# A change to a kernel

A Trainium2 kernel in raw Bass. Each change is traced through the code before it is run; then its result is given, and at the end why.

## The inputs

From the reference program:

~~~python
D_MODEL = 1024
BATCH = 1
SEQ = 128
DEPTH = 2
DEC_BATCH = 1
DEC_SEQ = 256
PAST_LEN = 128
GRID_W = 64
N_EVEN = (DEPTH + 1) // 2
N_ODD = DEPTH // 2
NORM_EPS = 1e-6
ROPE_BASE = 10000.0
HA = 4
DKA = 128
DVA = 128
GLA_CHUNK = 16
HB = 4
DKB = 128
DVB = 128
MLSTM_CHUNK = 64
HQ_C = 8
HKV_C = 2
G_C = HQ_C // HKV_C
HD_C = 64
WINDOW = 128
BAND_BLOCK = 128
H_D = 8
D_CQ = 384
D_C = 256
NOPE = 64
ROPE = 32
VD = 64
Q_BLOCK = 128
D_FF = -(-8 * D_MODEL // (3 * 256)) * 256
MIX_EVEN = HA * DVA + HB * DVB
MIX_ODD = HQ_C * HD_C + H_D * VD
EVEN_SPLITS = (HA * DKA, HA * DKA, HA * DKA, HA * DVA, HA * DVA, HB * DKB, HB * DKB, HB * DVB, HB * DVB, 4 * HB)
ODD_SPLITS = (HQ_C * HD_C, HKV_C * HD_C, HKV_C * HD_C, D_CQ, D_C, ROPE)
P_EVEN = sum(EVEN_SPLITS)
P_ODD = sum(ODD_SPLITS)
F32 = jnp.float32
kernel_name = 'hybrid_diffusion_prefix_trunk_step'
~~~

The reference program's inputs, by name, type and shape:

~~~text
x_prompt: float32 [1, 128, 1024]
x_sample: float32 [1, 256, 1024]
state_hgrn: float32 [1, 1, 2, 4, 128, 128]
state_mlstm_c: float32 [1, 1, 2, 4, 128, 128]
state_mlstm_n: float32 [1, 1, 2, 4, 128]
state_mlstm_m: float32 [1, 1, 2, 4]
cache_swa_k: float32 [1, 1, 128, 2, 64]
cache_swa_v: float32 [1, 1, 128, 2, 64]
cache_mla_ckv: float32 [1, 1, 128, 256]
cache_mla_krope: float32 [1, 1, 128, 32]
c: float32 [1, 1024]
c_ctx: float32 [1024]
w_in_even: float32 [1, 1024, 4624]
hgrn_lower_bounds: float32 [2, 2, 512]
hgrn_norm_g: float32 [1, 128]
mlstm_gate_bias: float32 [1, 4, 4]
mlstm_norm_g: float32 [1, 128]
w_out_even: float32 [1, 1024, 1024]
w_in_odd: float32 [1, 1024, 1440]
swa_sink: float32 [1, 8]
mla_q_norm_g: float32 [1, 384]
mla_w_uq: float32 [1, 384, 768]
mla_kv_norm_g: float32 [1, 256]
mla_w_uk: float32 [1, 256, 512]
mla_w_uv: float32 [1, 256, 512]
w_out_odd: float32 [1, 1024, 1024]
ada_w: float32 [2, 1024, 6144]
ada_b: float32 [2, 6144]
norm1_g: float32 [2, 1024]
norm2_g: float32 [2, 1024]
ffn_w1: float32 [2, 1024, 2816]
ffn_w3: float32 [2, 1024, 2816]
ffn_w2: float32 [2, 2816, 1024]
final_norm_g: float32 [1024]
~~~

## The kernel

This version passes the check below. Parts that the changes do not touch are left out, as marked.

~~~python
from contextlib import ExitStack
import numpy as np
import concourse.bass as bass
from concourse import mybir
F32 = mybir.dt.float32
F32R = mybir.dt.float32r
BF16 = mybir.dt.bfloat16
I32 = mybir.dt.int32
ALU = mybir.AluOpType
ACT = mybir.ActivationFunctionType
AX = mybir.AxisListType
P = 128
D = 1024
DT = D // P
# ... lines 15 to 20 stand in the diff
FT = FF // P
# ... lines 22 to 25 left out
TK = T + P
BIG = 1e30
TURN_LAG, VALUE_LAG = 2, 3
PR = 3
LEVELS = [0, 1, 2, 4, 8, 16, 32, 64]
TURN_HEADS = {2: (0, 1), 3: (2, 3, 4), 5: (5,), 7: (6,)}
ROWS = {}
# ... lines 33 to 64 left out
        turn = np.zeros((d, d), np.float32)
# ... lines 66 to 95 left out
def ada_units(place):
    at = 0
    for name, n in ADA_PLACES.items():
        if name == place:
            return range(at, at + n)
# ... lines 101 to 106 stand in the diff
    add = lambda name, n, kt, cols, first=0: units.extend((name, first + i, kt, cols) for i in range(n))
    def ada(place, first=0, end=None):
# ... lines 109 to 152 left out
def build(nc, I, O):
    units = plan_units()
    RAW, SPLIT = 3, 2
    number = {(n, i): u for u, (n, i, _, _) in enumerate(units)}
    native = [n.startswith("ada") for n, _, _, _ in units]
    split_units = [u for u in range(len(units)) if not native[u]]
    split_index = {u: s for s, u in enumerate(split_units)}
    native_index = {u: s for s, u in enumerate(u for u in range(len(units)) if native[u])}
    ctx = ExitStack()
    with ctx:
# ... lines 163 to 166 left out
        X = sb("X", [P, DT, T])
        h_hi = sb("h_hi", [P, DT, T], F32R)
        h_lo = sb("h_lo", [P, DT, T], F32R)
# ... lines 170 to 177 left out
        mod = sb("mod", [P, 2, 48, 2])
        gain = sb("gain", [P, 4, DT, 2])
# ... lines 180 to 186 left out
        rstd = sb("rstd", [P, 2, T])
        ht = sb("ht", [P, 2, T])
        eps_col = sb("eps_col", [P, 1])
        neg_sink = sb("neg_sink", [P, 8])
        gates = sb("gates", [P, 178])
        def overlay(tensors):
            with ExitStack() as phase:
                return [phase.enter_context(nc.sbuf_tensor(n, s, dt)) for n, s, dt in tensors]
# ... lines 195 to 197 left out
        (q, PFSI, kf, kb, SF, PX, Qd, Kd, Am, S0, C0, va, vb, ga, E67, qm, km, tot, cols) = overlay(
            [("q", HB, F32), ("PFSI", [P, 2, H, T], F32)] + [(n, HB, F32) for n in ("kf", "kb", "SF", "PX", "Qd", "Kd")]
            + [("Am", [P, NCH, H, P], F32), ("S0", [P, 2, H, P], F32), ("C0", [P, 2, H, P + 1], F32),
               ("va", [P, NCH, 512], F32), ("vb", [P, NCH, H, P + 1], F32), ("ga", [P, NCH, 512], F32),
# ... lines 202 to 221 stand in the diff
        y_rstd = sq[:, 0, 0:NCH]
        def cst(name):
            a, k = CONSTS[name]
# ... lines 225 to 230 stand in the diff
        S1 = flat(q)[:, 0:1024].rearrange("p (d h v) -> p d h v", d=2, h=H)
        Sout = flat(PX)[:, 0:1024].rearrange("p (d h v) -> p d h v", d=2, h=H)
# ... lines 233 to 259 left out
        class Ring:
# ... lines 261 to 264 left out
            def fill(self, pe, key):
                m = self.at[key] = len(self.at)
                if m >= self.n:
                    pe.wait_ge(self.free[m % self.n], m // self.n)
                return self.places[self.banks[m % self.n]]
            def filled(self, eng, key):
                eng.wait_ge(self.done, self.at[key] + 1)
                return self.places[self.banks[self.at[key] % self.n]]
            def read(self, key):
                return self.free[self.at[key] % self.n]
            def was_read(self, eng, key):
                eng.wait_ge(self.read(key), self.at[key] // self.n + 1)
        dense = Ring("dense", [2, 0, 1])
        adas = Ring("ada", [3, 4])
        misc = Ring("misc", [5, 6, 7])
# ... lines 280 to 284 left out
        S = {}
        def signal(*names):
            for n in names:
                S[n] = sem(n)
        signal("raw_in0", "raw_in1", "raw_in2", "hi_ready", "lo_ready", "half_used")
# ... lines 290 to 296 stand in the diff
        signal("gates_log", "gates_ready", "gates_abs", "rows_m", "m_cols", "m_cols_exp", "A_ready", "k_in_ready", "h_done",
# ... lines 298 to 350 left out
        def _(pe):
            def weight(u, kt, k, c, n=P):
                at = units[u][3] * k + c
                return high(split_index[u])[:, at:at + n], low_part(split_index[u])[:, at:at + n]
            def three(out, terms, first=True, last=True):
                for j, (s_hi, s_lo, m_hi, m_lo) in enumerate(terms):
                    pe.matmul(out, s_hi, m_hi, start=first and j == 0, stop=False)
                    pe.matmul(out, s_hi, m_lo, start=False, stop=False)
                    mm = pe.matmul(out, s_lo, m_hi, start=False, stop=last and j == len(terms) - 1)
                return mm
# ... lines 361 to 368 left out
            def features(key, u, c, k_tiles=DT, x=(h_hi, h_lo), n=T):
                out = dense.fill(pe, key)[:, 0:n]
                for k in range(k_tiles):
                    unit_ready(u, k)
# ... lines 373 to 386 stand in the diff
                    release[u] = (dense.done, dense.at[keys[1]] + 1)
            def tokens(key, u, c, n, chunk, k_tiles=DT, x=(h_hi, h_lo), out=None, more=False, last=True):
                bk = dense.fill(pe, key) if out is None else out[0]
                at = 0 if out is None else out[1]
                terms = []
                for k in range(k_tiles):
                    w1, w2 = weight(u, k_tiles, k, c, n)
                    s = slice(chunk * P, chunk * P + P)
                    terms.append((x[0][:, k, s], x[1][:, k, s], w1, w2))
                for j, (s_hi, s_lo, m_hi, m_lo) in enumerate(terms):
                    unit_ready(u, j)
                    pe.matmul(bk[:, at:at + n], s_hi, m_hi, start=j == 0, stop=False)
                    pe.matmul(bk[:, at:at + n], s_hi, m_lo, start=False, stop=False)
                    mm = pe.matmul(bk[:, at:at + n], s_lo, m_hi, start=False, stop=j == k_tiles - 1)
                if last:
                    mm.then_inc(dense.done, 1)
                    release[u] = (dense.done, dense.at[key] + 1)
                return bk
# ... lines 405 to 424 left out
            def turn(ring, key, parts):
                bk = ring.fill(pe, key)
                for at, src in parts:
                    rows, cols = src.shape
                    tr = pe.transpose(bk[0:cols, at:at + rows], src, const[0:rows, 0:rows])
                tr.then_inc(ring.done, 1)
# ... lines 431 to 459 left out
            def modulation(place, first=0, end=None, between=None):
                for n in ada_units(place)[first:end]:
                    u = number[(f"ada{n // 24}", n % 24)]
                    pe.wait_ge(raw_in[u % RAW], raw_need[u])
                    mm = strips(ada_bank(n), n % 4, raw[u % RAW][:, 0:2048].rearrange("p (k n) -> p k n", k=2))
                    if n % 4 < 3:
                        mark(mm, ("ada", n))
                        release[u] = (S["half_used"], marks[("ada", n)])
                    else:
                        mm.then_inc(adas.done, 1)
                        release[u] = (adas.done, adas.at[("ada", n // 4)] + 1)
                        columns_to(n // 4)
                    if between is not None:
                        between()
                        between = None
            def stat(n):
                out = misc.fill(pe, ("stat", n))
                for i in range(2):
                    pe.wait_ge(S["sq_ready"], 2 * n + i + 1)
                    mm = pe.matmul(out[:, 0:T], ones, sq[:, i, :], start=i == 0, stop=i == 1)
                mm.then_inc(misc.done, 1)
# ... lines 481 to 483 left out
            def first_outputs(l, ready, first=0, end=DT):
                first_features([("out", l, m) for m in range(2)], number[(f"out{l}", 0)], ready, first, end)
# ... lines 486 to 497 stand in the diff
                        columns_to(first_vada if l == 0 else 12)
                    if l == 0 and f in vada_at_up:
                        columns_to(first_vada + vada_at_up[f] + 1)
                for m in range(DT):
                    out = dense.fill(pe, ("down", l, m))[:, 0:T]
                    for half in range(2):
                        u = number[(f"down{l}", 2 * m + half)]
                        for k in range(11):
                            unit_ready(u, k)
# ... lines 507 to 513 stand in the diff
                            release[u] = (S["half_used"], marks[("half", l, m)])
# ... lines 515 to 702 left out
            modulation("mlstm_norm")
            first_outputs(0, 8, 6, DT)
# ... lines 705 to 715 stand in the diff
            def square_sums(key, k_tiles, n0, first, end, out):
                for k in range(first, end):
                    pe.wait_ge(S["cq_sq"], n0 + k + 1)
                    mm = pe.matmul(out[:, 0:T], ones, sq[:, k % 2, :], start=k == 0, stop=k == k_tiles - 1)
                    if k < k_tiles - 1:
# ... lines 721 to 757 stand in the diff
            modulation("cq")
# ... lines 759 to 860 left out
            for tile in dict.fromkeys(job_tile):
# ... lines 862 to 868 stand in the diff
# ... lines 869 to 954 left out
        def _(act):
            own = [0]
            split_at = [0]
            def step(ins):
                own[0] += 1
                ins.then_inc(S["act_own"], 1)
                act.wait_ge(S["act_own"], own[0])
            def split_to(end):
                while split_at[0] < min(end, len(split_units)):
                    s = split_at[0]
                    u = split_units[s]
                    n = units[u][2] * units[u][3]
                    act.wait_ge(raw_in[u % RAW], raw_need[u])
                    if s in former:
                        act.wait_ge(*release[split_units[former[s]]])
                    act.activation(high(s)[:, 0:n], raw[u % RAW][:, 0:n], ACT.Copy)\
                        .then_inc(S["hi_ready"], 1)
                    split_at[0] += 1
# ... lines 973 to 975 left out
            def end_of(name, n):
                return split_index[number[(name, n - 1)]] + 1
            def evacuate(ring, key, dst, src, func=ACT.Copy, **kw):
                bk = ring.filled(act, key)
# ... lines 980 to 1001 stand in the diff
# ... lines 1002 to 1006 left out
                    r, at = n % 4 * 2, D * (p % 6)
# ... lines 1008 to 1025 stand in the diff
                        act.dma_start(y_g, I["final_norm_g"].partition_broadcast(P)).then_inc(S["g_in"], 16)
                for m in range(DT):
                    if l == 0:
                        fetch_vada(("down", m))
# ... lines 1030 to 1037 stand in the diff
                src = {1: lambda: a.rearrange("(r e) -> r e", e=P),
# ... lines 1039 to 1047 left out
            act.activation(cond[:, :, 0:2], bk[:, 0:2 * DT].rearrange("p (c k) -> p k c", c=2), ACT.Silu)\
                .then_inc(misc.read("cond"), 1)
# ... lines 1050 to 1057 left out
            for c in range(NCH):
                for g in range(2):
# ... lines 1060 to 1066 stand in the diff
            act.dma_start(const[:, 2 * P:NCONST], I["shape_constants"][:, 2 * P:NCONST]).then_inc(S["rest_in"], 16)
            for j in range(12):
# ... lines 1069 to 1071 left out
                dst, f = ((q, ACT.Silu), (PF, ACT.Sigmoid), (SI, ACT.Sigmoid))[j // 4]
                act.activation(dst[:, h, :], bk[:, 0:T], f).then_inc(dense.read(("in0", j)), 1)
# ... lines 1074 to 1204 left out
            evacuate(mix, "n_out", n_out, lambda b: b[0:8, 0:P])
            head_high(2 * H - 1)
# ... lines 1207 to 1218 stand in the diff
            cache += [(cin_r[:, i, :], I["cache_mla_krope"].rearrange("b n t e -> (b n t) e")) for i in range(4)]
            adas.filled(act, ("ada", first_vada + VADA // 4 - 1))
# ... lines 1221 to 1227 stand in the diff
                m = act.activation(band_r[:, t, :], cst(f"band{t}"), ACT.Copy)
# ... lines 1229 to 1238 stand in the diff
                bk = misc.filled(act, key)
                act.activation(rstd[:, i, :], bk[:, 0:T], ACT.Ln, bias=eps_col[:, :], scale=1.0 / (k_tiles * P))\
                    .then_inc(misc.read(key), 1)
            def root_of(i):
                misc.was_read(act, low_rank[i][0])
                act.activation(rstd[:, i, :], rstd[:, i, :], ACT.Exp, scale=-0.5).then_inc(S["cq_rstd"], 1)
# ... lines 1245 to 1255 left out
            take(("ckv", 1), ckvf[:, 1, :])
# ... lines 1257 to 1263 stand in the diff
            root_of(1)
            for k in range(5):
                act.wait_ge(S["cq_t"], k + 1)
                dst, src = (cq_hi[:, k, :], cqf[:, k, :]) if k < 3 else (ckv_hi[:, k - 3, 0:T], ckvf[:, k - 3, :])
                act.activation(dst, src, ACT.Copy).then_inc(S["cqhi"], 1)
# ... lines 1269 to 1272 left out
            for j in range(2, 4):
# ... lines 1274 to 1280 stand in the diff
            act.activation(ckv_hi[:, :, T:TK], bk[:, 2 * P:512].rearrange("p (k t) -> p k t", k=2), ACT.Copy)\
# ... lines 1282 to 1296 left out
            act.activation(out_r[:], bk[:, 3 * P:3 * P + 32], ACT.Copy).then_inc(misc.read(("ctx_cache",)), 1)
# ... lines 1298 to 1302 left out
            for n in range(len(jobs) + VALUE_LAG):
# ... lines 1304 to 1316 left out
                if n < len(jobs):
# ... lines 1318 to 1324 left out
                    for x in range(2):
                        for i in range(len(pairs)):
                            c = x * len(pairs) + i
                            e = act.activation(pr_[:, 384 * x + i * nk:384 * x + (i + 1) * nk],
                                               both[:, 512 * x + i * nk:512 * x + (i + 1) * nk], ACT.Exp,
                                               scale=scale, bias=s_[:, 1, c:c + 1], accum_out=s_[:, 2, c:c + 1])
                    if kind == "swa":
                        e = act.activation(s_[:, 3, 0:nh], s_[:, 3, 0:nh], ACT.Exp)
                    e.then_inc(score.read(("s", n)), 1)
                m = n - VALUE_LAG
                if m >= 0 and ends[m][1]:
                    bk = pvs.filled(act, ("pv", job_tile[m]))
                    act.activation(mix_part(h_hi, job_tile[m]), mix_bank(bk, job_tile[m]), ACT.Copy)\
# ... lines 1338 to 1347 stand in the diff
            act.wait_ge(S["y_rstd_ready"], 1)
# ... lines 1349 to 1357 left out
        def _(dve):
# ... lines 1359 to 1361 left out
            def step(ins):
                own[0] += 1
                ins.then_inc(S["dve_own"], 1)
                dve.wait_ge(S["dve_own"], own[0])
            biases_made = [0]
            def biases_to(end):
                while biases_made[0] < end:
# ... lines 1369 to 1371 left out
                    dve.tensor_tensor(mod[:, l, t:t + 8, :].rearrange("p (g j) c -> p j g c", j=2),
# ... lines 1373 to 1375 left out
                                      ALU.add).then_inc(adas.read(("mod", p)), 1)
                    adas.was_read(dve, ("mod", p))
                    biases_made[0] += 1
            def take_rows(p):
# ... lines 1380 to 1382 left out
                dve.tensor_copy(ada_row[:, p % 2, :], bk[:, 0:256]).then_inc(adas.read(("ada", p)), 1)
                biases_to(p)
            def modulation(place, first=0, end=None):
                for n in ada_units(place)[first:end]:
                    if n % 4 == 3:
                        take_rows(n // 4)
            def gains(n):
                l, k = n // 2, 1 + 3 * (n % 2)
# ... lines 1391 to 1417 stand in the diff
                elif m < DT - 1:
                    step(dve.tensor_tensor(sq[:, 1, :], X[:, m, :], X[:, m, :], ALU.mult))
                    ins = dve.tensor_tensor(sq[:, 0, :], sq[:, 0, :], sq[:, 1, :], ALU.add)
                    if m < DT - 2:
                        step(ins)
                    else:
                        ins.then_inc(S["sq_ready"], 1)
                        dve.wait_ge(S["sq_ready"], 2 * n + 1)
                else:
                    dve.tensor_tensor(sq[:, 1, :], X[:, m, :], X[:, m, :], ALU.mult).then_inc(S["sq_ready"], 1)
            def take_y(m):
# ... lines 1429 to 1432 left out
                dve.tensor_tensor(y_tok[:, :, f], bk[:, 0:T].rearrange("p (c e) -> p c e", c=NCH),
                                  y_g[:, f].unsqueeze(1).to_broadcast([P, NCH, P]), ALU.mult)\
                    .then_inc(misc.read(("y", m)), 1)
            def residual(key, n, l, m, k):
                bk = dense.filled(dve, key)
                for c, a, b in ((1, 0, TC), (0, TC, T)):
                    ins = dve.scalar_tensor_tensor(X[:, m, a:b], bk[:, a:b], mod[:, l, 8 * k + m, c:c + 1],
                                                   X[:, m, a:b], ALU.mult, ALU.add)
                ins.then_inc(dense.read(key), 1)
                dense.was_read(dve, key)
                add_squares(n, m)
# ... lines 1444 to 1460 stand in the diff
                        if f in vada_at_up:
                            biases_to(first_vada + vada_at_up[f] + 1)
                    if f == 1:
                        biases_to(first_vada if l == 0 else 12)
                low_u(FT - 1)
                if l == 0:
# ... lines 1467 to 1472 stand in the diff
                        take_rows(first_vada + VADA_AT_DOWN[m] // 4)
                    if l == 0 and m in vada_at_down:
                        biases_to(first_vada + vada_at_down[m] + 1)
            dve.memset(eps_col[:, :], EPS).then_inc(S["dve_own"], 1)
# ... lines 1477 to 1479 left out
            for c in range(NCH):
                for g in range(2):
                    bk = dense.filled(dve, ("x", c, g))
                    dve.tensor_copy(X[:, 4 * g:4 * g + 4, c * P:(c + 1) * P],
                                    bk[:, :].rearrange("p (j t) -> p j t", j=4)).then_inc(dense.read(("x", c, g)), 1)
            bk = misc.filled(dve, "vec")
            dve.tensor_copy(vec[:, :], bk[:, 0:NROWS]).then_inc(misc.read("vec"), 1)
            bk = misc.filled(dve, "ada_b")
            dve.tensor_copy(ada_b_col[:, :], bk[:, 0:96]).then_inc(misc.read("ada_b"), 1)
            bk = misc.filled(dve, "rowb")
            dve.tensor_copy(rowb[:, :], bk[:, 0:32]).then_inc(misc.read("rowb"), 1)
# ... lines 1491 to 1495 left out
                add_squares(0, m)
# ... lines 1497 to 1503 stand in the diff
            dve.tensor_tensor(bound_exp[:, 1, :], b1, bound_exp[:, 2, :], ALU.subtract).then_inc(S["bounds_ready"], 1)
# ... lines 1505 to 1711 left out
# ... lines 1712 to 1730 stand in the diff
                    .then_inc(misc.read(("rot", i)), 1)
# ... lines 1732 to 1744 stand in the diff
                    dve.tensor_tensor(cq_lo[:, k, :], cqf[:, k, :], cq_hi[:, k, :].bitcast(F32), ALU.subtract)\
                        .then_inc(S["cq_ready"], 1)
# ... lines 1747 to 1756 stand in the diff
            dve.tensor_tensor(ckv_lo[:, :, T:TK], bk[:, 2 * P:512].rearrange("p (k t) -> p k t", k=2),
                              ckv_hi[:, :, T:TK].bitcast(F32), ALU.subtract).then_inc(misc.read(("cache",)), 1)
            rope(6)
            rope(7)
            for n in range(len(jobs) + VALUE_LAG):
                if n < len(jobs):
                    kind, part, pairs, t, k0, nk = jobs[n]
                    scale = 64 ** -0.5 if kind == "swa" else 96 ** -0.5
# ... lines 1765 to 1778 left out
                if 1 <= n <= len(jobs):
# ... lines 1780 to 1786 left out
                    for x in range(2):
                        for i in range(np_):
                            c = x * np_ + i
                            p = pr[:, (n - 1) % PR, 384 * x + i * nk:384 * x + (i + 1) * nk]
                            ins = dve.tensor_scalar(p, p, s_[:, 4, c:c + 1], None, ALU.mult)
                    ins.then_inc(S["p_ready"], 1)
                if n >= VALUE_LAG and ends[n - VALUE_LAG][1]:
                    tile = job_tile[n - VALUE_LAG]
                    dve.wait_ge(S["pv_hi"], list(dict.fromkeys(job_tile)).index(tile) + 1)
                    bk = pvs.filled(dve, ("pv", tile))
                    dve.tensor_tensor(mix_part(h_lo, tile), mix_bank(bk, tile), mix_part(h_hi, tile).bitcast(F32),
# ... lines 1798 to 1805 stand in the diff
# ... lines 1806 to 1818 left out
def kernel(**inputs):
# ... lines 1820 to 1822 left out
    arrays, I, O = {}, {}, []
    for name in _INS + ["shape_constants"]:
        a = np.ascontiguousarray(inputs[name] if name in inputs else shape_constants())
        arrays[f"in_{name}"] = a
        I[name] = nc.dram_tensor(f"in_{name}", a.shape, mybir.dt.from_np(a.dtype), kind="ExternalInput").ap()
# ... lines 1828 to 1832 left out
~~~

## The check

Each version is built for the chip and then run in the instruction-level simulator with its race detector on. The run must end, and the outputs must be finite and agree with the reference within bounds. A version can fail by a data race, a semaphore race, a deadlock, NaN or inf, wrong values, a read of memory that it has not written, or a refusal by the build. The simulator fills memory that was never written with NaN and refuses most reads of bytes that still belong to an earlier tile.

## Change 1, to the kernel above

~~~diff
--- before.py
+++ after.py
@@ -15,6 +15,7 @@
 TC = 128
 TL = 256
 T = TC + TL
+TS, TX = T + 2, 400
 NCH = T // P
 H = 4
 FF = 2816
@@ -101,6 +102,8 @@
         at += n
     raise KeyError(place)
 OUT1_SPLITS = (13, 15)
+IN1_TAKES = [("cq", 0), ("cq", 1), ("cq", 2), ("ckv", 0), ("ckv", 1), ("kr",),
+             ("qc", 0), ("qc", 1), ("qc", 2), ("qc", 3), ("kc",), ("vc",)]
 SEAM_UNITS = (("up0", 0), ("in1", 3), ("up1", 0))
 def plan_units():
     units = []
@@ -202,20 +205,27 @@
                ("E67", [P, 2, 512], F32), ("qm", HB, F32), ("km", HB, F32), ("tot", [P, 2, H], F32),
                ("cols", [P, 40], F32)])
         PF, SI = PFSI[:, 0], PFSI[:, 1]
-        (const_odd, qc, kT, vt, cqf, ckvf, cq_hi, cq_lo, ckv_hi, ckv_lo, kr4, qn, qr, kn, vm, krr, rt, pr, pT,
-         cin_k, cin_c, cin_r, ident_r, band_r, out_k, out_c, out_r, st) = overlay([
+        (const_odd, qc, kT, vt, cqf, ckvf, cq_hi, cq_lo, ckv_hi, ckv_lo, kr4, krr, rt, cin_k, cin_c, cin_r,
+         ident_r, band_r, out_k, out_c, out_r, st, xt, vcT, qn, qr, kn, vm, pr, pT) = overlay([
             ("const_odd", [P, NALL - NCONST], F32), ("qc", [P, 4, T], F32), ("kT", [P, TK], F32), ("vt", [P, 4, P], F32), ("cqf", [P, 3, T], F32),
             ("ckvf", [P, 2, T], F32), ("cq_hi", [P, 3, T], F32R), ("cq_lo", [P, 3, T], F32R),
             ("ckv_hi", [P, 2, TK], F32R), ("ckv_lo", [P, 2, TK], F32R), ("kr4", [P, TK], F32),
-            ("qn", [P, 4, T], F32), ("qr", [P, 2, T], F32), ("kn", [P, 4, TK], F32), ("vm", [P, 4, 512], F32),
-            ("krr", [P, T], F32), ("rt", [P, 2, TL], F32), ("pr", [P, PR, 768], F32), ("pT", [P, 2, 768], F32),
+            ("krr", [P, T], F32), ("rt", [P, 2, TL], F32),
             ("cin_k", [P, P], F32), ("cin_c", [P, 256], F32), ("cin_r", [P, 4, 32], F32),
             ("ident_r", [P, P], BF16), ("band_r", [P, 2, P], BF16),
-            ("out_k", [P, P], F32), ("out_c", [P, 256], F32), ("out_r", [P, 32], F32), ("st", [P, PR, 5, 4], F32)])
+            ("out_k", [P, P], F32), ("out_c", [P, 256], F32), ("out_r", [P, 32], F32), ("st", [P, PR, 5, 4], F32),
+            ("xt", [P, 2, TX], F32), ("vcT", [P, T], F32),
+            ("qn", [P, 4, T], F32), ("qr", [P, 2, T], F32), ("kn", [P, 4, TK], F32), ("vm", [P, 4, 512], F32),
+            ("pr", [P, PR, 768], F32), ("pT", [P, 2, 768], F32)])
         _, x_hi, x_lo = overlay([("below", [P, 22848], F32), ("x_hi", [P, 2048], F32R), ("x_lo", [P, 2048], F32R)])
-        u_hi, u_lo, sa, uf, vada_raw = overlay([
-            ("u_hi", [P, FT, T], F32R), ("u_lo", [P, FT, T], F32R), ("sa", [P, 2, T], F32), ("uf", [P, 2, T], F32),
-            ("vada_raw", [P, 2, 2048], F32)])
+        u_hi_end, u_lo_end, vada_raw, sa, uf, xg_hi, xg_lo = overlay([
+            ("u_hi_end", [P, FT - DT, T], F32R), ("u_lo_end", [P, FT - DT, T], F32R), ("vada_raw", [P, 2, 2048], F32),
+            ("sa", [P, 2, TX], F32), ("uf", [P, 2, TX], F32),
+            ("xg_hi", [P, DT, TX], F32R), ("xg_lo", [P, DT, TX], F32R)])
+        def u_hi(f):
+            return h_hi[:, f, :] if f < DT else u_hi_end[:, f - DT, :]
+        def u_lo(f):
+            return h_lo[:, f, :] if f < DT else u_lo_end[:, f - DT, :]
         y_all = vada_raw[:].rearrange("p a b -> p (a b)")
         y_tok = y_all[:, 0:NCH * D].rearrange("p (c e) -> p c e", c=NCH)
         y_g = y_all[:, NCH * D:NCH * D + D]
@@ -225,6 +235,7 @@
             return const[:, a:a + k] if a < NCONST else const_odd[:, a - NCONST:a - NCONST + k]
         ident, ones = cst("ident"), cst("ones")
         flat = lambda t: t[:].rearrange("p a b -> p (a b)")
+        rs = flat(ht)[:, 0:TS]
         kt4 = [flat(kf)[:, 0:512], flat(kf)[:, 512:1024], flat(kf)[:, 1024:1536], flat(q)[:, 1024:1536]]
         token_heads = lambda ap: ap.rearrange("p (c h v) -> p c h v", c=NCH, h=H)
         ob = flat(kb).rearrange("p (c e) -> p c e", c=NCH)
@@ -290,7 +301,7 @@
         signal("cond_clear", "const_in", "c_in", "rest_in", "rows_in", "adab_in", "small_in", "m0_in", "x_in", "state_in", "c0_in", "cache_in", "odd_in")
         signal("bounds_exp", "vada_half")
         signal("sq_ready", "rstd_ready", "ht_ready", "hhi_ready", "h_ready")
-        signal("uhi_ready", "u_ready")
+        signal("uhi_ready", "u_ready", "silu_ready", "uf_ready", "taken")
         signal("pe_own", "dve_own", "act_own")
         signal("bounds_ready", "level_ready", "kfin_ready", "qi_ready",
                "s_out")
@@ -373,14 +384,14 @@
                     mm = three(out, [(*weight(u, k_tiles, k, c), x[0][:, k, 0:n], x[1][:, k, 0:n])], k == 0, k == k_tiles - 1)
                 mm.then_inc(dense.done, 1)
                 release[u] = (dense.done, dense.at[key] + 1)
-            def first_features(keys, u, ready, first=0, end=DT):
+            def first_features(keys, u, ready, first=0, end=DT, x=(h_hi, h_lo), n=T):
                 if first == 0:
-                    first_outs[:] = [dense.fill(pe, key)[:, 0:T] for key in keys]
+                    first_outs[:] = [dense.fill(pe, key)[:, 0:n] for key in keys]
                 for k in range(first, end):
                     unit_ready(u, k)
                     pe.wait_ge(S["h_ready"], ready + k + 1)
                     for i, out in enumerate(first_outs):
-                        mm = three(out, [(*weight(u, DT, k, i * P), h_hi[:, k, :], h_lo[:, k, :])], k == 0, k == DT - 1)
+                        mm = three(out, [(*weight(u, DT, k, i * P), x[0][:, k, 0:n], x[1][:, k, 0:n])], k == 0, k == DT - 1)
                         if k == DT - 1:
                             mm.then_inc(dense.done, 1)
                 if end == DT:
@@ -486,12 +497,18 @@
             def out_projection(l):
                 for m in range(2, DT):
                     features(("out", l, m), number[(f"out{l}", m // 2)], m % 2 * P)
+            def normed_features(keys, u, ready, n):
+                first_features(keys, u, ready, 0, 4, (xg_hi, xg_lo), TS)
+                stat(n)
+                first_features(keys, u, ready, 4, DT, (xg_hi, xg_lo), TS)
+            def normed(key, u, c):
+                features(key, u, c, x=(xg_hi, xg_lo), n=TS)
             def ffn(l, ready):
-                first_features([("gate", l, 0), ("up", l, 0)], number[(f"up{l}", 0)], ready)
+                normed_features([("gate", l, 0), ("up", l, 0)], number[(f"up{l}", 0)], ready, 2 * l + 1)
                 for f in range(1, FT):
                     u = number[(f"up{l}", f)]
-                    features(("gate", l, f), u, 0)
-                    features(("up", l, f), u, P)
+                    normed(("gate", l, f), u, 0)
+                    normed(("up", l, f), u, P)
                     if l == 0 and f in VADA_AT_UP:
                         vada_step(VADA_AT_UP[f])
                     if f == 1:
@@ -507,7 +524,7 @@
                             f = 11 * half + k
                             if m == 0:
                                 pe.wait_ge(S["u_ready"], FT * l + f + 1)
-                            mm = three(out, [(*weight(u, 11, k, 0), u_hi[:, f, :], u_lo[:, f, :])],
+                            mm = three(out, [(*weight(u, 11, k, 0), u_hi(f), u_lo(f))],
                                        f == 0, f == FT - 1)
                         if half == 0:
                             mark(mm, ("half", l, m))
@@ -705,11 +722,13 @@
             for key in list(mix.at)[-4:]:
                 mix.was_read(pe, key)
             out_projection(0)
-            modulation("norm1", between=lambda: stat(1))
+            modulation("norm1")
             ffn(0, 16)
-            modulation("norm2", between=lambda: stat(2))
+            modulation("norm2")
             in1 = lambda i: number[("in1", i)]
             turn_s, turn_m = cst("swa_turn"), cst("mla_turn")
+            def was_taken(key):
+                pe.wait_ge(S["taken"], IN1_TAKES.index(key) + 1)
             def rotate(key, matrix, src):
                 out = misc.fill(pe, key)
                 pe.matmul(out[:, 0:TL], matrix, src, start=True, stop=True).then_inc(misc.done, 1)
@@ -721,37 +740,37 @@
                         mark(mm, (key, k))
                     else:
                         mm.then_inc(misc.done, 1)
-            first_features([("cq", 0), ("cq", 1)], in1(3), 24)
-            features(("cq", 2), in1(4), 0)
-            features(("ckv", 0), in1(4), P)
+            normed_features([("cq", 0), ("cq", 1)], in1(3), 24, 2)
+            normed(("cq", 2), in1(4), 0)
+            normed(("ckv", 0), in1(4), P)
             cq_sums = misc.fill(pe, "cq_norm")
             square_sums("cq_norm", 3, 0, 0, 2, cq_sums)
-            features(("ckv", 1), in1(5), 0)
+            normed(("ckv", 1), in1(5), 0)
             square_sums("cq_norm", 3, 0, 2, 3, cq_sums)
-            features(("kr",), in1(5), 32)
-            features(("qc", 0), in1(0), 0)
+            normed(("kr",), in1(5), 32)
+            normed(("qc", 0), in1(0), 0)
             square_sums("ckv_norm", 2, 3, 0, 2, misc.fill(pe, "ckv_norm"))
-            features(("qc", 1), in1(0), P)
+            normed(("qc", 1), in1(0), P)
             pe.wait_ge(S["odd_in"], 16)
-            dense.was_read(pe, ("kr",))
+            was_taken(("kr",))
             out = misc.fill(pe, ("rep",))
             pe.matmul(out[:, 0:T], cst("rep")[96:128, :], krr[96:128, :], start=True, stop=True).then_inc(misc.done, 1)
             for j in range(2, 4):
-                features(("qc", j), in1(1), j % 2 * P)
-                dense.was_read(pe, ("qc", j - 2))
+                normed(("qc", j), in1(1), j % 2 * P)
+                was_taken(("qc", j - 2))
                 rotate(("rot", j - 2), turn_s, qc[:, j - 2, P:T])
-            features(("kc",), in1(2), 0)
-            dense.was_read(pe, ("qc", 2))
+            normed(("kc",), in1(2), 0)
+            was_taken(("qc", 2))
             rotate(("rot", 2), turn_s, qc[:, 2, P:T])
-            bk = None
-            for c in range(NCH):
-                bk = tokens(("vc",), in1(2), P, P, c, out=None if c == 0 else (bk, P * c), last=c == 2)
-            dense.was_read(pe, ("qc", 3))
+            normed(("vc",), in1(2), P)
+            was_taken(("qc", 3))
             rotate(("rot", 3), turn_s, qc[:, 3, P:T])
-            dense.was_read(pe, ("kc",))
+            was_taken(("kc",))
             rotate(("rot", 4), turn_s, kT[:, P:T])
             misc.was_read(pe, ("rep",))
             rotate(("rot", 5), turn_m, kr4[:, P:T])
+            was_taken(("vc",))
+            turn(misc, ("vc_turned",), [(c * P, vcT[:, c * P:(c + 1) * P]) for c in range(NCH)])
             pe.wait_ge(S["cache_in"], 16 * 7)
             turn(misc, ("cache",), [(0, cin_k[:]), (P, cin_r[:].rearrange("p a b -> p (a b)")),
                                     (2 * P, cin_c[:, 0:P]), (3 * P, cin_c[:, P:2 * P])])
@@ -862,7 +881,6 @@
                 pvs.was_read(pe, ("pv", tile))
             first_outputs(1, 16)
             out_projection(1)
-            stat(3)
             ffn(1, 32)
             turn_y(DT - 1)
             out = misc.fill(pe, "y_stat")
@@ -980,22 +998,38 @@
                 act.activation(dst, src(bk), func, **kw).then_inc(ring.read(key), 1)
             def square(src, i):
                 act.activation(sq[:, i % 2, :], src, ACT.Square).then_inc(S["cq_sq"], 1)
-            def norm(n, base):
+            def root(n, out):
                 bk = misc.filled(act, ("stat", n))
-                act.activation(rstd[:, 0, :], bk[:, 0:T], ACT.Ln, bias=eps_col[:, :], scale=1.0 / D)\
+                act.activation(out, bk[:, 0:T], ACT.Ln, bias=eps_col[:, :], scale=1.0 / D)\
                     .then_inc(misc.read(("stat", n)), 1)
                 misc.was_read(act, ("stat", n))
-                act.activation(rstd[:, 0, :], rstd[:, 0, :], ACT.Exp, scale=-0.5).then_inc(S["rstd_ready"], 1)
-                if n < 4:
-                    l, k = n // 2, 3 * (n % 2)
-                    for m in range(DT):
-                        act.wait_ge(S["ht_ready"], base + m + 1)
-                        for c, a, b in ((1, 0, TC), (0, TC, T)):
-                            ins = act.activation(h_hi[:, m, a:b], ht[:, m % 2, a:b], ACT.Identity,
-                                                 bias=mod[:, l, 8 * k + m, c:c + 1])
-                        ins.then_inc(S["hhi_ready"], 1)
+                act.activation(out, out, ACT.Exp, scale=-0.5).then_inc(S["rstd_ready"], 1)
+            def first_norm():
+                root(0, rstd[:, 0, :])
+                for m in range(DT):
+                    act.wait_ge(S["ht_ready"], m + 1)
+                    for c, a, b in ((1, 0, TC), (0, TC, T)):
+                        ins = act.activation(h_hi[:, m, a:b], ht[:, m % 2, a:b], ACT.Identity,
+                                             bias=mod[:, 0, m, c:c + 1])
+                    ins.then_inc(S["hhi_ready"], 1)
+            def gained(key, n, m):
+                dense.was_read(act, key)
+                for c, a, b in ((1, 0, TC), (0, TC, T)):
+                    ins = act.activation(xg_hi[:, m, a:b], X[:, m, a:b], ACT.Copy, scale=gain[:, n, m, c:c + 1])
+                ins.then_inc(S["hhi_ready"], 1)
             def out_projection(l, n):
+                split_to(split_index[number[(f"out{l}", 2)]] + 1)
+                gained(("out", l, 0), n, 0)
+                gained(("out", l, 1), n, 1)
+                split_to(split_index[number[(f"up{l}", 0)]] + 1)
+                gained(("out", l, 2), n, 2)
+                split_to(split_index[number[(f"out{l}", 3)]] + 1)
+                gained(("out", l, 3), n, 3)
+                gained(("out", l, 4), n, 4)
                 split_to(split_index[number[(f"up{l}", 1)]] + 1)
+                for m in range(5, DT):
+                    gained(("out", l, m), n, m)
+                root(n, rs[:, 0:T])
             def fetch_vada(step_key):
                 if step_key in fetch_at:
                     n = fetch_at[step_key]
@@ -1008,18 +1042,18 @@
                     act.dma_start(vada_raw[:, n % 2, :].rearrange("p (k n) -> p k n", k=2),
                                   I["ada_w"][p // 6].rearrange("(k p) n -> p k n", p=P)[:, r:r + 2, at:at + D])\
                         .then_inc(vada_in[n % 2], 16)
-            def ffn(l, n):
-                end = end_of(f"up{l}", FT)
+            def ffn(l):
                 for f in range(FT):
                     ahead(f"up{l}", f)
                     if l == 0:
                         fetch_vada(("up", f))
-                    bk = dense.filled(act, ("gate", l, f))
-                    if f >= 2:
-                        dense.was_read(act, ("up", l, f - 2))
-                    act.activation(sa[:, f % 2, :], bk[:, 0:T], ACT.Silu).then_inc(dense.read(("gate", l, f)), 1)
-                    dense.was_read(act, ("up", l, f))
-                    act.activation(u_hi[:, f, :], uf[:, f % 2, :], ACT.Copy).then_inc(S["uhi_ready"], 1)
+                    i = f % 2
+                    dense.was_read(act, ("gate", l, f))
+                    for c, a, b in ((1, 0, TC), (0, TC, T)):
+                        ins = act.activation(sa[:, i, a:b], sa[:, i, a:b], ACT.Silu, bias=sa[:, i, T + c:T + c + 1])
+                    ins.then_inc(S["silu_ready"], 1)
+                    act.wait_ge(S["uf_ready"], FT * l + f + 1)
+                    act.activation(u_hi(f), uf[:, i, 0:T], ACT.Copy).then_inc(S["uhi_ready"], 1)
                 if l == 1:
                     dense.filled(act, ("up", 1, FT - 1))
                     with nc.allow_non_contiguous_dma(reason="one row for all partitions"):
@@ -1030,8 +1064,10 @@
                     if m == DT - 2:
                         act.preload_act_table_set("natural_log_exp_and_others")
                     split_to(min(split_index[number[(f"down{l}", 2 * m + 1)]] + SPLIT, len(split_units)))
-                if l == 0:
-                    split_to(split_index[number[("in1", 4)]] + 1)
+                    if l == 0:
+                        if m == DT - 1:
+                            split_to(split_index[number[("in1", 4)]] + 1)
+                        gained(("down", 0, m), 2, m)
             def load_rows(name):
                 at, k = ROWS[name]
                 a = I[name]
@@ -1060,7 +1096,7 @@
                     dense.was_read(act, ("x", c, g))
             split_to(1)
             act.preload_act_table_set("natural_log_exp_and_others")
-            norm(0, 0)
+            first_norm()
             split_to(SPLIT)
             act.wait_ge(S["bounds_ready"], 1)
             act.activation(bound_exp[:, 0:2, :], bound_exp[:, 0:2, :], ACT.Exp).then_inc(S["bounds_exp"], 1)
@@ -1207,12 +1243,11 @@
             mix.was_read(act, "n_out")
             act.dma_start(O[4].rearrange("b n d h k -> (b n d h) k"), n_out).then_inc(S["c_sent"], 16)
             out_projection(0, 1)
-            norm(1, 16)
             split_to(split_index[number[("up0", 2)]] + 1)
             act.wait_ge(S["s_out"], 16)
             act.wait_ge(S["m_sent"], 16)
             act.wait_ge(S["c_sent"], 32)
-            ffn(0, 2)
+            ffn(0)
             cache = [(cin_k[:], I["cache_swa_k"].rearrange("b n t h e -> (b n t) (h e)")),
                      (vt[:, 3, :], I["cache_swa_v"].rearrange("b n t h e -> (b n t) (h e)")),
                      (cin_c[:], I["cache_mla_ckv"].rearrange("b n t e -> (b n t) e"))]
@@ -1221,7 +1256,7 @@
             act.dma_start(const_odd[:, :], I["shape_constants"][:, NCONST:NALL]).then_inc(S["odd_in"], 16)
             for dst, src in cache:
                 act.dma_start(dst, src).then_inc(S["cache_in"], 16)
-            norm(2, 24)
+            root(2, rs[:, 0:T])
             act.activation(ident_r[:, :], ident, ACT.Copy)
             act.wait_ge(S["odd_in"], 16)
             for t in range(2):
@@ -1229,10 +1264,14 @@
             m.then_inc(S["masks_ready"], 1)
             end = end_of("uv", 2)
             low_rank = (("cq_norm", cqf, 3), ("ckv_norm", ckvf, 2))
-            def take(key, dst):
-                evacuate(dense, key, dst, lambda b: b[:, 0:T])
+            def take(key, dst, p=0):
+                i = IN1_TAKES.index(key) % 2
+                dense.was_read(act, key)
+                for c, a, b in ((1, 0, TC), (0, TC, T)):
+                    ins = act.activation(dst[:, a:b], xt[p:, i, a:b], ACT.Identity, bias=xt[p:, i, T + c:T + c + 1])
+                ins.then_inc(S["taken"], 1)
             def square_of(key, src, k):
-                dense.was_read(act, (key, k))
+                act.wait_ge(S["taken"], IN1_TAKES.index((key, k)) + 1)
                 square(src[:, k, :], k)
             def log_of(i):
                 key, src, k_tiles = low_rank[i]
@@ -1257,7 +1296,7 @@
             log_of(0)
             square_of("ckv", ckvf, 0)
             square_of("ckv", ckvf, 1)
-            evacuate(dense, ("kr",), krr[96:128, :], lambda b: b[96:128, 0:T])
+            take(("kr",), krr[96:128, :], 96)
             ahead("in1", 0, end)
             root_of(0)
             log_of(1)
@@ -1274,7 +1313,8 @@
                 take(("qc", j), qc[:, j, :])
             ahead("in1", 2, end)
             take(("kc",), kT[:, 0:T])
-            evacuate(dense, ("vc",), vt[:, 0:3, :], lambda b: b[:, 0:T].rearrange("p (c e) -> p c e", c=3))
+            take(("vc",), vcT[:, :])
+            evacuate(misc, ("vc_turned",), vt[:, 0:3, :], lambda b: b[:, 0:T].rearrange("p (c e) -> p c e", c=3))
             bk = misc.filled(act, ("cache",))
             act.activation(kT[:, T:TK], bk[:, 0:P], ACT.Copy)
             act.activation(kr4[:, T:TK], bk[:, P:2 * P], ACT.Copy)
@@ -1338,10 +1378,9 @@
                         .then_inc(S["pv_hi"], 1)
             act.wait_ge(S["odd_sent"], 64)
             out_projection(1, 3)
-            norm(3, 32)
             split_to(split_index[number[("up1", 2)]] + 1)
             act.wait_ge(S["odd_sent"], 64)
-            ffn(1, 4)
+            ffn(1)
             bk = misc.filled(act, "y_stat")
             step(act.activation(y_rstd, bk[:, 0:NCH], ACT.Ln, bias=eps_col[:, :], scale=1.0 / D))
             act.activation(y_rstd, y_rstd, ACT.Exp, scale=-0.5).then_inc(S["y_rstd_ready"], 1)
@@ -1391,27 +1430,36 @@
                 step(dve.tensor_scalar(gain[:, n], mod[:, l, 8 * k:8 * k + 8, :], 1.0, None, ALU.add))
                 g = vec[:, ROWS[f"norm{n % 2 + 1}_g"][0] + 8 * l:][:, 0:8]
                 step(dve.tensor_tensor(gain[:, n], gain[:, n], g.unsqueeze(2).to_broadcast([P, 8, 2]), ALU.mult))
-            def norm(n, base, place):
-                l, k = n // 2, 3 * (n % 2)
+            def first_norm():
                 def low(m):
-                    dve.wait_ge(S["hhi_ready"], base + m + 1)
+                    dve.wait_ge(S["hhi_ready"], m + 1)
                     for c, a, b in ((1, 0, TC), (0, TC, T)):
-                        ins = dve.scalar_tensor_tensor(h_lo[:, m, a:b], ht[:, m % 2, a:b], mod[:, l, 8 * k + m, c:c + 1],
+                        ins = dve.scalar_tensor_tensor(h_lo[:, m, a:b], ht[:, m % 2, a:b], mod[:, 0, m, c:c + 1],
                                                        h_hi[:, m, a:b].bitcast(F32), ALU.add, ALU.subtract)
                     ins.then_inc(S["h_ready"], 1)
-                dve.wait_ge(S["rstd_ready"], n + 1)
+                dve.wait_ge(S["rstd_ready"], 1)
                 for m in range(DT):
                     if m >= 2:
-                        dve.wait_ge(S["h_ready"], base + m - 1)
+                        dve.wait_ge(S["h_ready"], m - 1)
                     for c, a, b in ((1, 0, TC), (0, TC, T)):
-                        ins = dve.scalar_tensor_tensor(ht[:, m % 2, a:b], X[:, m, a:b], gain[:, n, m, c:c + 1],
+                        ins = dve.scalar_tensor_tensor(ht[:, m % 2, a:b], X[:, m, a:b], gain[:, 0, m, c:c + 1],
                                                        rstd[:, 0, a:b], ALU.mult, ALU.mult)
                     ins.then_inc(S["ht_ready"], 1)
                     if m:
                         low(m - 1)
-                    if place is not None and m == 1:
-                        modulation(place)
                 low(DT - 1)
+            def shift_columns(n):
+                shift = mod[:, n // 2, 24 * (n % 2):24 * (n % 2) + 8, :]
+                step(dve.tensor_copy(xg_hi[:, :, T:TS], shift))
+                dve.tensor_tensor(xg_lo[:, :, T:TS], shift, xg_hi[:, :, T:TS].bitcast(F32), ALU.subtract)
+            def gained_low(n, m):
+                if m == 0:
+                    shift_columns(n)
+                dve.wait_ge(S["hhi_ready"], 8 + 8 * n + m + 1)
+                for c, a, b in ((1, 0, TC), (0, TC, T)):
+                    ins = dve.scalar_tensor_tensor(xg_lo[:, m, a:b], X[:, m, a:b], gain[:, n, m, c:c + 1],
+                                                   xg_hi[:, m, a:b].bitcast(F32), ALU.mult, ALU.subtract)
+                ins.then_inc(S["h_ready"], 1)
             def add_squares(n, m):
                 if m == 0:
                     step(dve.tensor_tensor(sq[:, 0, :], X[:, 0, :], X[:, 0, :], ALU.mult))
@@ -1444,17 +1492,23 @@
             def ffn(l):
                 def low_u(f):
                     dve.wait_ge(S["uhi_ready"], FT * l + f + 1)
-                    dve.tensor_tensor(u_lo[:, f, :], uf[:, f % 2, :], u_hi[:, f, :].bitcast(F32), ALU.subtract)\
+                    dve.tensor_tensor(u_lo(f), uf[:, f % 2, 0:T], u_hi(f).bitcast(F32), ALU.subtract)\
                         .then_inc(S["u_ready"], 1)
+                dve.wait_ge(S["rstd_ready"], 2 * l + 2)
                 for f in range(FT):
-                    dense.was_read(dve, ("gate", l, f))
-                    bk = dense.filled(dve, ("up", l, f))
-                    if f >= 2:
-                        dve.wait_ge(S["u_ready"], FT * l + f - 1)
-                    dve.tensor_tensor(uf[:, f % 2, :], sa[:, f % 2, :], bk[:, 0:T], ALU.mult)\
-                        .then_inc(dense.read(("up", l, f)), 1)
+                    i = f % 2
+                    bk = dense.filled(dve, ("gate", l, f))
+                    dve.tensor_tensor(sa[:, i, 0:TS], bk[:, 0:TS], rs, ALU.mult).then_inc(dense.read(("gate", l, f)), 1)
                     if f:
                         low_u(f - 1)
+                    bk = dense.filled(dve, ("up", l, f))
+                    dve.tensor_tensor(uf[:, i, 0:TS], bk[:, 0:TS], rs, ALU.mult).then_inc(dense.read(("up", l, f)), 1)
+                    dense.was_read(dve, ("up", l, f))
+                    dve.wait_ge(S["silu_ready"], FT * l + f + 1)
+                    for c, a, b in ((1, 0, TC), (0, TC, T)):
+                        ins = dve.scalar_tensor_tensor(uf[:, i, a:b], uf[:, i, a:b], uf[:, i, T + c:T + c + 1],
+                                                       sa[:, i, a:b], ALU.add, ALU.mult)
+                    ins.then_inc(S["uf_ready"], 1)
                     if l == 0:
                         if f in VADA_AT_UP and VADA_AT_UP[f] % 4 == 3:
                             take_rows(first_vada + VADA_AT_UP[f] // 4)
@@ -1467,6 +1521,8 @@
                     gains(2)
                 for m in range(DT):
                     residual(("down", l, m), 2 * l + 2, l, m, 5)
+                    if l == 0:
+                        gained_low(2, m)
                     if l == 1 and m:
                         take_y(m - 1)
                     if l == 0 and VADA_AT_DOWN[m] % 4 == 3:
@@ -1497,7 +1553,9 @@
             modulation("start", 4)
             biases_to(2)
             gains(0)
-            norm(0, 0, None)
+            first_norm()
+            dve.wait_ge(S["h_ready"], DT)
+            dve.memset(rs[:, T:TS], 1.0)
             b0, b1 = col("hgrn_lower_bounds")[:, 0:8], col("hgrn_lower_bounds")[:, 8:16]
             step(dve.tensor_tensor(bound_exp[:, 2, :], b0, b1, ALU.max))
             dve.tensor_tensor(bound_exp[:, 0, :], b0, bound_exp[:, 2, :], ALU.subtract)
@@ -1712,19 +1770,18 @@
             gains(1)
             for m in range(DT):
                 residual(("out", 0, m), 1, 0, m, 2)
-            dense.was_read(dve, ("out", 0, 7))
-            norm(1, 16, "norm1")
+                gained_low(1, m)
+            modulation("norm1")
             dve.wait_ge(S["s_out"], 16)
             dve.wait_ge(S["m_sent"], 16)
             dve.wait_ge(S["c_sent"], 32)
             ffn(0)
-            norm(2, 24, None)
             def rope(i):
                 x = (qc[:, i, P:T] if i < 4 else kT[:, P:T] if i == 4 else kr4[:, P:T] if i == 5
                      else qr[:, i - 6, P:T])
                 kind = "swa" if i < 5 else "mla"
                 if i == 4:
-                    dense.was_read(dve, ("kc",))
+                    dve.wait_ge(S["taken"], IN1_TAKES.index(("kc",)) + 1)
                 bk = misc.filled(dve, ("rot", i))
                 dve.tensor_tensor(rt[:, 0, :], x, cst(kind + "_cos"), ALU.mult)
                 dve.tensor_tensor(rt[:, 1, :], bk[:, 0:TL], cst(kind + "_sin"), ALU.mult)\
@@ -1732,13 +1789,26 @@
                 misc.was_read(dve, ("rot", i))
                 dve.tensor_tensor(x, rt[:, 0, :], rt[:, 1, :], ALU.add).then_inc(S["roped"], 1)
                 dve.wait_ge(S["roped"], i + 1)
+            def scale(key, p=0):
+                i = IN1_TAKES.index(key)
+                bk = dense.filled(dve, key)
+                if i >= 2:
+                    dve.wait_ge(S["taken"], i - 1)
+                dve.tensor_tensor(xt[p:, i % 2, 0:TS], bk[p:, 0:TS], rs[p:], ALU.mult).then_inc(dense.read(key), 1)
+            def low_rank(i, first, end):
+                dve.wait_ge(S["cq_rstd"], i + 1)
+                for k in range(first, end):
+                    src = cqf[:, k, :] if i == 0 else ckvf[:, k - 3, :]
+                    g = col("mla_q_norm_g", k) if i == 0 else col("mla_kv_norm_g", k - 3)
+                    dve.scalar_tensor_tensor(src, src, g, rstd[:, i, :], ALU.mult, ALU.mult).then_inc(S["cq_t"], 1)
             gains(3)
-            for k in range(5):
-                i = 0 if k < 3 else 1
-                dve.wait_ge(S["cq_rstd"], i + 1)
-                src = cqf[:, k, :] if i == 0 else ckvf[:, k - 3, :]
-                g = col("mla_q_norm_g", k) if i == 0 else col("mla_kv_norm_g", k - 3)
-                dve.scalar_tensor_tensor(src, src, g, rstd[:, i, :], ALU.mult, ALU.mult).then_inc(S["cq_t"], 1)
+            dve.wait_ge(S["rstd_ready"], 3)
+            for key in IN1_TAKES[0:5]:
+                scale(key)
+            scale(("kr",), 96)
+            low_rank(0, 0, 3)
+            scale(("qc", 0))
+            low_rank(1, 3, 5)
             for k in range(5):
                 dve.wait_ge(S["cqhi"], k + 1)
                 if k < 3:
@@ -1747,10 +1817,17 @@
                 else:
                     dve.tensor_tensor(ckv_lo[:, k - 3, 0:T], ckvf[:, k - 3, :], ckv_hi[:, k - 3, 0:T].bitcast(F32),
                                       ALU.subtract).then_inc(S["ckv_ready"], 1)
+            scale(("qc", 1))
+            scale(("qc", 2))
             dve.wait_ge(S["odd_in"], 16)
-            for i in range(5):
+            rope(0)
+            scale(("qc", 3))
+            rope(1)
+            scale(("kc",))
+            rope(2)
+            scale(("vc",))
+            for i in range(3, 6):
                 rope(i)
-            rope(5)
             modulation("cq")
             dve.wait_ge(S["cache_ready"], 1)
             bk = misc.filled(dve, ("cache",))
@@ -1798,8 +1875,7 @@
                                       ALU.subtract).then_inc(pvs.read(("pv", tile)), 1)
             for m in range(DT):
                 residual(("out", 1, m), 3, 1, m, 2)
-            dense.was_read(dve, ("out", 1, 7))
-            norm(3, 32, None)
+                gained_low(3, m)
             dve.wait_ge(S["odd_sent"], 64)
             ffn(1)
             take_y(DT - 1)
~~~

### Trace

1. The diff in order.
 - Constants: `TS` = 386, `TX` = 400, and `IN1_TAKES` with twelve keys.
 - Odd overlay: reordered, with `xt` and `vcT` added. FFN overlay: `u_hi_end`, `u_lo_end`, `xg_hi` and `xg_lo` added, and `u_hi(f)` for f<8 now lives in `h_hi`.
 - `rs = flat(ht)[:, 0:TS]`; new semaphores `silu_ready`, `uf_ready` and `taken`.
 - PE: normed features over 386 columns, `stat(n)` after four k tiles, `vc` made feature-major and then turned.
 - ACT: `root`, `first_norm`, `gained`, in-place Silu, `take` from `xt`.
 - DVE: `shift_columns`, `gained_low`, a new `ffn` body, `scale`, ropes interleaved, and a memset of `rs[:, T:TS]`.

2. Space. In 4-byte words the FFN overlay is 5376+5376+4096 = 14848, then `sa` and `uf` reach 16448, `xg_hi` 19648, `xg_lo` 22848. That is exactly the size of `below`, so the seam slots `x_hi` and `x_lo` do not overlap `xg`. In the odd overlay, everything through `vcT` ends at 12608 words plus `const_odd`. `xg` starts at 16448, leaving 3840 words for `const_odd`, whose printed members look well below that. `qr`, `kn`, `vm` and `pr` overlap `xg`, but they are filled from PE results issued after the last normed matmul. Closed.

3. Arithmetic. Column T+c of the gate bank holds the weight times shift c. DVE multiplies the bank by `rs`, so columns 0..383 get the root and columns 384 and 385 must be multiplied by 1. Silu and `take` then use T+1 for columns 0..127 and T+0 for the rest, matching the c order in `mod`. 386 fp32 columns fit one 2 KiB bank. The design is right provided `rs[:, T:TS]` is 1 at every use.

4. Counts. `first_norm` brings `h_ready` and `hhi_ready` to 8, and the layer 0 mix to 16. `gained_low(1,0)` waits `hhi_ready` 8+8+0+1 = 17, n=2 waits 25 and n=3 waits 33, the old bases plus one. `rstd_ready` is 2 for `ffn(0)`, 3 for in1 and 4 for `ffn(1)`. `stat(1)` waits `sq_ready` 3 and 4. All agree.

5. FFN slots, f=0, 1, 2, 21. The removed wait on `u_ready` guarded `uf[:, f % 2]`. At f=2, `low_u(0)` ran in trip 1 before the up multiply of trip 1, and `dense.was_read(dve, ("up", l, 1))` waits for that later instruction. The Trainium skill gives VectorE a strict FIFO, so `low_u(0)` is done. `sa[0]` was read by ACT before `silu_ready` 1 and by the DVE product before the same later wait. The DVE product waits `silu_ready`, ACT waits `uf_ready`, and `low_u(21)` waits `uhi_ready`. Same-engine reads after writes in the new body have waits between them. Closed.

6. `h_hi` reuse. `u_hi(0)` is written after gate 0 and up 0 are filled, hence after all out matmuls on `h_hi`. The down matmuls read it, in1 reads `xg`, and the attention mix writes later. Closed.

7. In1 slots. `scale(key)` at i waits `taken` ≥ i-1, so entry i-2 has left its slot: i=2 waits 1, i=6 waits 5, i=11 waits 10. `kr` uses partitions 96 onward on `xt`, `rs` and the bank alike. Dense order cq0, cq1, cq2, ckv0, ckv1, kr, qc0 over three banks is freed by DVE in that order. DVE waits `cq_rstd` 2 before `qc1`; PE reaches the ckv sums after `qc0`, whose bank was `ckv0`'s. `rot0` follows `qc2` and `was_taken(qc0)`; `rope(0)` comes after `scale(qc2)`. `vc_turned` takes `rot3`'s misc bank and DVE reaches `rope(3)` after `scale(vc)`. No cycle.

8. Out projection on layer 0. DVE stops in `gained_low(1, m)` for ACT. While ACT splits `up0` 1, DVE has read out 4, so PE can fill out 5, 6 and 7 and release `out0` units 2 and 3. At down m=7 ACT splits through `in1` 4 before `gained`, while DVE has not yet taken the last ada rows. Whether PE needs those rows first depends on left-out plan lines, so this stays open.

9. `gained(("out", 0, 0), 1, 0)` writes over C0, `va`, `vb` and `ga` before the waits on `s_out`, `m_sent` and `c_sent`. `Sout` lies in PX, words 9216 to 10752, clear of 16448. The sources of the other two are in left-out lines, and that stays open too.

10. Who owns `ht` between the memset and `ffn(0)`? The memset puts 1.0 at flat positions 384 and 385, which are `ht[:, 1, 0:2]`. It runs once, right after `first_norm`, and `root` rewrites only 0:T. In the passing version `norm(1, 16)` made ACT wait `ht_ready` 17 for m=0, though norm 0 adds only 8 and norm 1's own first increment would make 9. For that version not to hang, eight more increments of `ht_ready` must come from the layer 0 mix. `norm(2, 24)` and `norm(3, 32)` confirm exactly eight, in layer 0 only.

11. Eight increments match the eight head tiles of the mix, each [P, T], alongside eight of `hhi_ready` and eight of `h_ready`. That is the `ht` → `h_hi` → `h_lo` handoff of the norm. If these tiles pass through `ht[:, m % 2, :]`, odd ones overwrite positions 384 and 385. Nothing printed restores them before `ffn(0)`. The shift contributions of gate, up and in1 would then be scaled by leftover head values: finite, ordered and wrong. The mix lines are left out, so this is a strong inference rather than a certainty.

12. Weighing. The synchronisation that can be followed closes. The riskiest place is the single early memset of `rs[:, T:TS]` inside a buffer whose ready semaphore is evidently used again by the mix. The forecast is finite wrong values from clobbered unit columns, with a pass if the mix uses another buffer under that semaphore. Behind it stand the unseen ada order at down m=7 and the unseen output sources under `xg`.

Verdict before the run: it gives wrong values (chance of passing: 47 in 100).

### Result

The version passed the check. It also gave the right result on a Trainium2 chip.

## Why change 1 passed

A near version failed with a data race:

~~~text
RaceCondition: Single-core race (core 0)
WRITE(ht) without proper synchronization with prior op READ(ht) which is DVE instruction #63, but this WRITE is only synchronized with DVE instructions through #60.
Prior Instruction I-9341 : DVE TensorScalarPtr wait:S[hhi_ready]>=8 out=[dt.float32r@h_lo_set+2688:[[3072, 128], [1, 128]]] in=[dt.float32@ht_set+384:[[768, 128], [1, 128]], dt.float32@mod_set+15:[[192, 128], [1, 1]], dt.float32@h_hi_set+2688:[[3072, 128], [1, 128]]] op0=AluOpType.add reverse0=False op1=AluOpType.subtract reverse1=False apply_transpose=False is_tensor_scalar_addr=False is_scalar_tensor_tensor=True is_tensor_tensor_scan=False negate_second_output=False 
[cut]
~~~

From that version to this one:

~~~diff
--- before.py
+++ after.py
@@ -1555,4 +1555,5 @@
             gains(0)
             first_norm()
+            dve.wait_ge(S["h_ready"], DT)
             dve.memset(rs[:, T:TS], 1.0)
             b0, b1 = col("hgrn_lower_bounds")[:, 0:8], col("hgrn_lower_bounds")[:, 8:16]
~~~

The easiest place to break is the constant pair behind the shift columns. `rs = flat(ht)[:, 0:TS]` puts `rs[:, T:TS]` at flat elements 384 and 385, which are `ht[:, 1, 0:2]`. `first_norm` ends with `low(DT - 1)`, and m = 7 reads `ht[:, 1, a:b]`. The added `dve.memset(rs[:, T:TS], 1.0)` then overwrites two of those elements.

The near version lacked only `dve.wait_ge(S["h_ready"], DT)`. Its message gives the prior read as `ht_set+384`, 128 elements, with `mod_set+15` and `h_lo_set+2688`. That is m = 7, c = 1, columns 0 to 127. It says this write to `ht` was ordered only through DVE #60, while the read is #63. The message does not print the writing instruction. It is the memset: the added wait stands directly in front of it, and it is the only printed DVE write to `ht` after `first_norm`.

`low` increments `h_ready` on its second instruction, after the c = 1 read. The eighth increment therefore covers both reads, because VectorE is a strict FIFO (Trainium skill, PSUM page).

The rule comes from the message: issue order on VectorE does not count as ordering a read before a later write. The near version on a chip: not run. This version gave the right result on the chip, so the ones survived to the feed-forward.

The trace in hindsight. Step 10 went wrong. It says the memset "runs once, right after `first_norm`" and never weighs `dve.wait_ge(S["h_ready"], DT)` between them, nor the m = 7 read of `ht[:, 1]`. That left the real risk unexamined.

Steps 10 and 11 then took eight extra `ht_ready` increments as a sign that `ht` itself is rewritten. The count is right, but a semaphore's name does not name the buffer written. No printed line between the memset and `ffn(0)` writes `ht[:, 1, 0:2]`, because `root` stops at `rs[:, 0:T]`. The forecast of wrong values rested on an unprinted write, and the passing result rules out any harmful clobber.

Step 8 is true but understates one point. `gained(("out", l, 4), n, 4)` precedes `split_to` of up0 1, so DVE can finish `gained_low(1, 4)` and also read out 5 before it stalls. PE has more room than stated, and the conclusion stands. Step 9 has a slip: `gained(("out", 0, 0), 1, 0)` writes only `xg_hi[:, 0, 0:T]`, words 16448 to 16832, which lie inside C0 (16384 to 17416). `va`, `vb` and `ga` are overwritten by other writes to `xg_hi` and `xg_lo`. Steps 8 and 9 left two questions open, and the run showed no fault at either.

To carry over. When a change writes constants into the spare part of an existing buffer, map the slice to flat elements, find the last earlier read of them even on the same engine, and look for a semaphore wait between the two. Do not infer a write to a buffer from the reuse of a semaphore's name.
